# A change to a kernel

A Trainium2 kernel in Tile for eight cores. Each change is traced through the code before it is run; then its result is given, and at the end why.

## The inputs

From the reference program:

~~~python
D_MODEL = 1024
BATCH = 1
SEQ = 1024
DEPTH = 1
GRID_W = 64
CTX_LEN = 256
N_MIXERS = 2
N_MOD = 6
NORM_EPS = 1e-6
NA_HEADS = 16
NA_HEAD_DIM = D_MODEL // NA_HEADS
NA_WIN_H = 8
NA_WIN_W = 16
HY_FILTER_WIDTH = 64
HY_EMB_DIM = 33
HY_BANDS = (HY_EMB_DIM - 1) // 2
HY_SHORT_WIDTH = 3
HY_DECAY_TARGET = 1e-2
HY_SHORT_DECAY_PCT = 0.3
HY_LONG_DECAY_PCT = 1.5
D_FF = 2816
FFN_CONV_WIDTH = 3
kernel_name = 'hybrid_na_hyena_diffusion_block'
~~~

The reference program's inputs, by name, type and shape, before any split over the cores:

~~~text
x: bfloat16 [1, 1024, 1024]
c: bfloat16 [1, 1024]
ctx: bfloat16 [1, 256, 1024]
c_ctx: bfloat16 [1024]
l0_w_mod: bfloat16 [1024, 6144]
l0_b_mod: bfloat16 [6144]
l0_norm1: bfloat16 [1024]
l0_norm2: bfloat16 [1024]
l0_na_w_qkv: bfloat16 [1024, 3072]
l0_na_q_gain: bfloat16 [64]
l0_na_k_gain: bfloat16 [64]
l0_na_rpb: bfloat16 [16, 15, 31]
l0_na_w_o: bfloat16 [1024, 1024]
l0_ffn_w_up: bfloat16 [1024, 5632]
l0_ffn_conv_w: bfloat16 [3, 2816]
l0_ffn_conv_b: bfloat16 [2816]
l0_ffn_w_down: bfloat16 [2816, 1024]
l1_w_mod: bfloat16 [1024, 6144]
l1_b_mod: bfloat16 [6144]
l1_norm1: bfloat16 [1024]
l1_norm2: bfloat16 [1024]
l1_hy_w_in: bfloat16 [1024, 3072]
l1_hy_b_in: bfloat16 [3072]
l1_hy_short_w: bfloat16 [3, 3072]
l1_hy_short_b: bfloat16 [3072]
l1_hy_f_w1: bfloat16 [33, 64]
l1_hy_f_b1: bfloat16 [64]
l1_hy_f_w2: bfloat16 [64, 64]
l1_hy_f_b2: bfloat16 [64]
l1_hy_f_w3: bfloat16 [64, 64]
l1_hy_f_b3: bfloat16 [64]
l1_hy_f_wout: bfloat16 [64, 2048]
l1_hy_f_freq: bfloat16 [64]
l1_hy_d_bias: bfloat16 [1024]
l1_hy_w_out: bfloat16 [1024, 1024]
l1_hy_b_out: bfloat16 [1024]
l1_ffn_w_up: bfloat16 [1024, 5632]
l1_ffn_conv_w: bfloat16 [3, 2816]
l1_ffn_conv_b: bfloat16 [2816]
l1_ffn_w_down: bfloat16 [2816, 1024]
~~~

## The kernel

This version passes the check below. Parts that the changes do not touch are left out, as marked.

~~~python
import numpy as np
import ml_dtypes
from concourse import act_sets, mybir
import concourse.bass as bass
F32 = mybir.dt.float32
BF = mybir.dt.bfloat16
H16 = mybir.dt.float16
ALU = mybir.AluOpType
AF = mybir.ActivationFunctionType
AX = mybir.AxisListType
ET = mybir.EngineType
G8 = [list(range(8))]
CORES = ("core_a", "core_b", "hbm")
D = 1024
KC0 = [0, 8, 24, 40]
NKC = [23, 31, 31, 24]
KR0 = [0, 4]
NKR = [11, 12]
MSK = {0: 0, 1: 1, 2: 1, 3: 2}
NEG = 1.0e30
EPS = 1e-6
def input_shard_spec():
    return {
        "c": (None, CORES),
        "c_ctx": (CORES,),
        "l0_w_mod": (CORES, None),
        "l0_na_rpb": (CORES, None, None),
        "l0_ffn_conv_w": (None, CORES),
        "l0_ffn_conv_b": (CORES,),
    }
def _masks():
    m = np.zeros((128, 6, 12 * 31), np.float32)
    for g in range(2):
# ... lines 34 to 41 stand in the diff
                kc = KC0[j] + np.arange(nc_)
                ok = ((kr >= r0) & (kr < r0 + 8))[:, None] & ((kc >= c0) & (kc < c0 + 16))[None, :]
                m[p, g * 3 + q3, : nk * nc_] = np.where(ok, 0.0, NEG).reshape(-1)
    return m.astype(ml_dtypes.bfloat16)
def kernel(tc, ins, outs):
    nc = tc.nc
    import contextlib
    with contextlib.ExitStack() as es:
        cp = es.enter_context(tc.tile_pool(name="const", bufs=1))
        wp = es.enter_context(tc.tile_pool(name="work", bufs=2))
        pp = es.enter_context(tc.tile_pool(name="psum", bufs=2, space=bass.MemoryType.PSUM))
        def T(shape, dt, name, tag=None):
            return cp.tile(shape, dt, name=name, tag=tag or name)
        es.enter_context(tc.manual_schedule(engines={ET.PE, ET.Activation, ET.DVE, ET.SP}))
        def mm_tile():
            return pp.tile([128, 512], F32, tag="mm", name="mm")
        def tp_tile():
            return pp.tile([128, 1024], H16, tag="tp", name="tp")
        def s_tile():
            return pp.tile([128, 1024], F32, tag="S", name="S")
        DEP = mybir.DependencyInfo(mybir.DependencyClass.Sync, mybir.DependencyReason.DATA)
# ... lines 63 to 122 stand in the diff
                for h in range(2):
# ... lines 124 to 166 stand in the diff
        cvr = T([4, 352], BF, "cvr")
        nc.sync.dma_start(out=cvr[0:3, :], in_=ins["l0_ffn_conv_w"][:, :])
        nc.sync.dma_start(out=cvr[3:4, :], in_=ins["l0_ffn_conv_b"][:].unsqueeze(0))
# ... lines 170 to 200 stand in the diff
        nc.vector.tensor_copy(vecT[:], vps2[:, 0:32])
# ... lines 202 to 207 stand in the diff
        nc.vector.tensor_reduce(m1s[:].rearrange("p k c -> p (k c)"), m1all[:].rearrange("p r f -> p f r"), AX.X, ALU.add)
# ... lines 209 to 333 stand in the diff
        nc.vector.tensor_tensor(qkg[:], gT32[:, 0:1], gT32[:, 1:2], ALU.mult)
# ... lines 335 to 357 stand in the diff
        m2s = T([128, 32], F32, "m2s")
        b2T = T([128, 32], F32, "b2T")
        md = {}
        def mod2():
            mps = mm_tile()
            for ch in range(32):
                nc.tensor.matmul(mps[:, ch:ch + 1], wm2[:, ch * 128:(ch + 1) * 128], sc[:, 0:1], start=True, stop=True)
            md["m2"] = nc.vector.tensor_copy(m2[:], mps[:, 0:32])
            with tc.collective(replica_groups=G8, shared_outs=[m2all[:]], sems=1) as cc:
                (rs,) = cc.sems
                n = cc.remote_dma_broadcast_einops(m2all[:], m2[:], remote_sem=rs, repeat="R p f -> S p R f")
                cc.wait_inc(rs, n, acquire=[m2all[:]])
        def mod2_b():
            tpb = pp.tile([128, 1024], BF, tag="tp", name="tpb")
            nc.tensor.transpose(tpb[:, 0:32], b2[:], identb[0:32, 0:32])
            nc.vector.tensor_copy(b2T[:], tpb[:, 0:32])
            nc.vector.tensor_reduce(m2s[:], m2all[:].rearrange("p r f -> p f r"), AX.X, ALU.add)
            nc.vector.tensor_tensor(m2s[:], m2s[:], b2T[:], ALU.add)
# ... lines 376 to 383 stand in the diff
            for k in range(8):
                nc.tensor.transpose(tpb[:, k * 128:(k + 1) * 128], xo[:, k * 128:(k + 1) * 128], identb[:])
            nc.vector.tensor_copy(xoT[:], tpb[:].rearrange("p (k r) -> p k r", k=8))
        wo = T([128, 8, D], BF, "wo", "wo")
        wup = T([128, 8, 2, 352], BF, "wup")
        wdA = T([128, 3, 3, D], BF, "wdA", "big1")
        wdB = T([128, 3, 3, D], BF, "wdB")
        wdC = T([128, 3, D], BF, "wdC", "wqkv")
        wdD = T([128, 3, D], BF, "wdD", "wdD")
        wdn = [wdB[:, 0], wdB[:, 1], wdB[:, 2], wdD[:], wdA[:, 0], wdA[:, 1], wdA[:, 2], wdC[:]]
        def load_wo():
            for i in range(4):
                after(nc.sync.dma_start(out=wo[:, 2 * i:2 * i + 2, :], in_=ins["l0_na_w_o"].rearrange("(k p) f -> p k f", p=128)[:, 2 * i:2 * i + 2, :]), md["m2"])
        def load_wup():
# ... lines 398 to 404 stand in the diff
        kT3 = kT[:, 0:1024].rearrange("p (r c) -> p r c", c=64)
        oTs = [T([128, 8, 64], H16, f"oTs{g}") for g in range(2)]
        oTr = [T([128, 8, 64], H16, f"oTr{g}") for g in range(2)]
        units = [(g, j, h) for g in range(2) for j in range(4) for h in range(2)]
        st = {}
        def geo(u):
            g, j, h = units[u]
            nr, ncl = NKR[g], NKC[j]
            n = 256 + nr * ncl
            nb0 = min(nr, 256 // ncl)
            off = 256 - nb0 * ncl
            chunks = [(0, 128), (128, 128)]
            for i in range(3):
                chunks.append((256 + 4 * i * ncl, min(4, nr - 4 * i) * ncl))
            return g, j, h, nr, ncl, n, nb0, off, chunks
        def at_s(p):
            Ss = [s_tile(), s_tile()]
            for piece in range(3):
                for hh in range(2):
# ... lines 424 to 430 stand in the diff
                        nc.tensor.matmul(S[:, off + 256:512], lhs, kT3[hp, KR0[g]:KR0[g] + nb0, KC0[j]:KC0[j] + ncl], start=True, stop=True)
                    elif nr > nb0:
                        nc.tensor.matmul(S[:, 512:512 + (nr - nb0) * ncl], lhs, kT3[hp, KR0[g] + nb0:KR0[g] + nr, KC0[j]:KC0[j] + ncl], start=True, stop=True)
            for hh in range(2):
                u = 2 * p + hh
                g, j, h, nr, ncl, n, nb0, off, chunks = geo(u)
                sb = wp.tile([128, 640], F32, tag="sb", name="sb", bufs=2)
                mx = wp.tile([128, 1], F32, tag="mx", name="mx", bufs=4)
                nc.vector.tensor_tensor_reduce(sb[:, 0:n], Ss[hh][:, off:off + n], Bt[g, MSK[j], h][:], 1.0, 3.0e38, ALU.add, ALU.min, mx[:])
                P = Pst[u % 4]
                st["exp", u] = nc.scalar.activation(P[:, 0:n], sb[:, 0:n], AF.Exp, bias=mx[:, 0:1], scale=-1.0)
                st[u] = P
        def at_t(u):
            g, j, h, nr, ncl, n, nb0, off, chunks = geo(u)
            P = st[u]
            tp = tp_tile()
            for ci, (c0, w) in enumerate(chunks):
                nc.tensor.transpose(tp[:, ci * 128:(ci + 1) * 128], P[:, c0:c0 + 128], ident)
            PT = wp.tile([128, 640], H16, tag="PT", name="PT", bufs=4)
            if u % 4 == 3:
                nc.scalar.copy(PT[:], tp[:, 0:640])
            else:
                nc.vector.tensor_copy(PT[:], tp[:, 0:640])
            st[u] = PT
        def at_v(u):
            g, j, h, nr, ncl, n, nb0, off, chunks = geo(u)
            PT = st[u]
            if h == 0:
                st["o", g, j] = mm_tile()
            ops = st["o", g, j]
            o = ops[:, h * 65:(h + 1) * 65]
            for ci, (c0, w) in enumerate(chunks):
                rhs = vctx[:, ci, h, :] if ci < 2 else V2[0:w, KR0[g] // 4 + ci - 2, j, h * 65:(h + 1) * 65]
                nc.tensor.matmul(o, PT[0:w, ci * 128:(ci + 1) * 128], rhs, start=(ci == 0), stop=(ci == 4))
            if h == 1:
                o3 = ops[:, 0:130].rearrange("p (h d) -> p h d", h=2)
                rc = wp.tile([128, 2, 1], F32, tag="rc", name="rc")
                nc.vector.reciprocal(rc[:], o3[:, :, 64:65])
                on = wp.tile([128, 2, 64], H16, tag="on", name="on")
                nc.vector.tensor_tensor(on[:], o3[:, :, 0:64], rc[:].broadcast_to([128, 2, 64]), ALU.mult)
                st["on", g, j] = on
# ... lines 472 to 478 stand in the diff
                (rs,) = cc.sems
                n = cc.remote_dma_broadcast_einops(oTr[g][:], oTs[g][:], remote_sem=rs, rearrange="R P S F -> S P R F")
                cc.wait_inc(rs, n, acquire=[oTr[g][:]])
        x1T = [T([128, 8, 64], F32, f"x1T{g}") for g in range(2)]
        h2 = [T([128, 8, 64], H16, f"h2_{g}") for g in range(2)]
        h2t = T([128, 2, 8, 512], H16, "h2t", "xin")
        h2all = [h2t[:, g] for g in range(2)]
        def oproj_a(g, half):
            if half == 0:
                st["sq", g] = wp.tile([128, 8, 64], BF, tag="w2", name="sq2", bufs=4)
                st["xA", g] = wp.tile([128, 8, 64], F32, tag="w2", name="x1A", bufs=4)
            ps3 = mm_tile()[:, 0:256].rearrange("p (j r) -> p j r", j=4)
            x1 = x1T[g]
            hs = slice(4 * half, 4 * half + 4)
            for j in range(4):
                for s in range(8):
                    jj = 4 * half + j
                    nc.tensor.matmul(ps3[:, j, :], wo[:, s, jj * 128:(jj + 1) * 128], oTr[g][:, s, :], start=(s == 0), stop=(s == 7))
            for j in range(4):
                jj = 4 * half + j
                nc.vector.scalar_tensor_tensor(x1[:, jj, :], ps3[:, j, :], G1[:, jj:jj + 1], xoT[:, jj, g * 64:(g + 1) * 64], ALU.mult, ALU.add)
            nc.scalar.activation(st["sq", g][:, hs, :], x1[:, hs, :], AF.Square)
            nc.gpsimd.tensor_tensor(st["xA", g][:, hs, :], x1[:, hs, :], A2[:, hs].unsqueeze(2).broadcast_to([128, 4, 64]), ALU.mult)
        def oproj_b(g):
            pn = st["pn", g] = mm_tile()
            for j in range(8):
                nc.tensor.matmul(pn[0:64, 0:1], st["sq", g][:, j, :], ones[:], start=(j == 0), stop=(j == 7))
            r2 = st["r2", g] = wp.tile([64, 1], F32, tag="r2", name="r2")
            nc.vector.tensor_scalar(r2[:], pn[0:64, 0:1], 1.0 / D, EPS, ALU.mult, ALU.add)
            nc.gpsimd.tensor_tensor(r2[:], r2[:], mhalf[0:64, 0:1], ALU.pow)
        def oproj_c(g):
            pn = st["pn", g]
            nc.tensor.matmul(pn[:, 64:128], st["r2", g][:, 0:1].broadcast_to([64, 128]), identf[:], start=True, stop=True)
            xr = wp.tile([128, 8, 64], F32, tag="w2", name="xr", bufs=4)
            nc.vector.tensor_tensor(xr[:], st["xA", g][:], pn[:, 64:128].unsqueeze(1).broadcast_to([128, 8, 64]), ALU.mult)
            nc.vector.tensor_tensor(h2[g][:], xr[:], SH2.unsqueeze(2).broadcast_to([128, 8, 64]), ALU.add)
            with tc.collective(replica_groups=G8, shared_outs=[h2all[g]], sems=1) as cc:
                (rs,) = cc.sems
                n = cc.remote_dma_broadcast_einops(h2all[g], h2[g][:].rearrange("p k r -> p (k r)"), remote_sem=rs, repeat="R p f -> S p R f")
                cc.wait_inc(rs, n, acquire=[h2all[g]])
        gT = [T([128, 3, 512], BF, f"gT{g}", ("mk", "gT1")[g]) for g in range(2)]
        gTr = [T([128, 8, 3, 64], BF, f"gTr{g}", f"wm{g + 1}") for g in range(2)]
# ... lines 521 to 528 left out
        def up_mm(g, t, i):
            hv = h2all[g].rearrange("p s (k r) -> p s k r", k=8)
            n = 128 if t < 2 else 96
            if i == 1:
                st["up", t] = s_tile()
            o = st["up", t][0:n, 512 * (1 - i):512 * (2 - i)]
            for k in range(8):
                nc.tensor.matmul(o, wup[:, k, i, t * 128:t * 128 + n], hv[:, :, k, :], start=(k == 0), stop=(k == 7))
        def up_ev(g, t):
            n = 128 if t < 2 else 96
            ps = st["up", t]
            pg, pa = ps[0:n, 0:512], ps[0:n, 512:1024]
            tt = wp.tile([128, 512], F32, tag="w2", name="tt", bufs=4)
            tv = tt[0:n, :]
            first = nc.scalar.activation(tv, pg, AF.Identity, bias=CB[0:n, t:t + 1], scale=CW[0:n, t, 1:2])
            nc.vector.scalar_tensor_tensor(tv[:, 1:512], pg[:, 0:511], CW[0:n, t, 0:1], tv[:, 1:512], ALU.mult, ALU.add)
            nc.vector.scalar_tensor_tensor(tv[:, 0:511], pg[:, 1:512], CW[0:n, t, 2:3], tv[:, 0:511], ALU.mult, ALU.add)
# ... lines 546 to 549 left out
            else:
                nc.vector.scalar_tensor_tensor(tv[:, 0:1], edge[0:n, t, 2:3], CW[0:n, t, 0:1], tv[:, 0:1], ALU.mult, ALU.add)
            ge = wp.tile([128, 512], F32, tag="w2", name="ge", bufs=4)
            nc.scalar.activation(ge[0:n, :], tv, AF.Gelu)
            m = 511 if g == 0 else 512
            nc.vector.tensor_tensor(gT[g][0:n, t, 0:m], pa[:, 0:m], ge[0:n, 0:m], ALU.mult)
            return first
        def up_edge():
            hv = h2all[1].rearrange("p s (k r) -> p s k r", k=8)
            pe = mm_tile()
            for t in range(3):
                n = 128 if t < 2 else 96
                for k in range(8):
                    nc.tensor.matmul(pe[0:n, t:t + 1], wup[:, k, 1, t * 128:t * 128 + n], hv[:, 0, k, 0:1], start=(k == 0), stop=(k == 7))
            nc.vector.tensor_copy(edge[:, 0:2, 3], pe[:, 0:2])
            nc.vector.tensor_copy(edge[0:96, 2, 3:4], pe[0:96, 2:3])
            e = wp.tile([128, 3], F32, tag="e", name="e")
            nc.vector.tensor_tensor(e[:], edge[:, :, 3], CW[:, :, 2], ALU.mult)
            nc.vector.tensor_tensor(e[:], e[:], edge[:, :, 0], ALU.add)
            e2 = wp.tile([128, 3], F32, tag="e2", name="e2")
            nc.scalar.activation(e2[:], e[:], AF.Gelu)
            nc.vector.tensor_tensor(gT[0][:, :, 511], e2[:], edge[:, :, 1], ALU.mult)
        def exchange_g(g):
            with tc.collective(replica_groups=G8, shared_outs=[gTr[g][:]], sems=1) as cc:
                (rs,) = cc.sems
                n = cc.remote_dma_broadcast_einops(gTr[g][:], gT[g][:].rearrange("p t (s f) -> p t s f", s=8), remote_sem=rs,
                                                   rearrange="R P t S F -> S P R t F")
                cc.wait_inc(rs, n, acquire=[gTr[g][:]])
        fin = [T([64, D], BF, f"fin{g}", ("xo", "Tall")[g]) for g in range(2)]
        finr = [T([64, 8, D], BF, f"finr{g}", ("wo", "xin")[g]) for g in range(2)]
        def down(g, parts):
            for j0, nj in parts:
                ps = mm_tile()
                ps3 = ps[:, 0:nj * 64].rearrange("p (j r) -> p j r", j=nj)
# ... lines 584 to 592 left out
                ob = wp.tile([128, nj, 64], BF, tag="w2", name="ob", bufs=4)
                for j in range(nj):
                    jj = j0 + j
                    nc.vector.scalar_tensor_tensor(ob[:, j, :], ps3[:, j, :], G2[:, jj:jj + 1], x1T[g][:, jj, :], ALU.mult, ALU.add)
# ... lines 597 to 599 left out
        def finish():
            if not pend:
                return
            g, j0, nj, ob = pend.pop()
            w = nj * 128
            tp = pp.tile([64, 1024], BF, tag="tp", name="tpo")
            for j in range(nj):
                nc.tensor.transpose(tp[:, j * 128:(j + 1) * 128], ob[:, j, :], identb[:])
            c0 = j0 * 128
            fs = fin[g][:, c0:c0 + w]
            nc.vector.tensor_copy(fs, tp[:, 0:w])
            ff = finr[g][:].rearrange("p s d -> p (s d)")[:, finpos[g]:finpos[g] + 8 * w]
            finpos[g] += 8 * w
            fr = ff.rearrange("p (s d) -> p s d", s=8)
            with tc.collective(replica_groups=G8, shared_outs=[fr], sems=1) as cc:
                (rs,) = cc.sems
                n = cc.remote_dma_broadcast_einops(fr, fs, remote_sem=rs, repeat="R p f -> S p R f")
                cc.wait_inc(rs, n, acquire=[fr])
            nc.sync.dma_start(out=outs[0][0, g * 512:(g + 1) * 512, c0:c0 + w].rearrange("(s p) d -> p s d", p=64), in_=fr)
        NP = len(units) // 2
        def attn_step(i):
            if i < NP:
                at_s(i)
            if 0 <= i - 1 < NP:
                at_t(2 * i - 2)
                at_t(2 * i - 1)
            if 0 <= i - 2 < NP:
                at_v(2 * i - 4)
                at_v(2 * i - 3)
            if 0 <= i - 3 < NP:
# ... lines 630 to 660 stand in the diff
                oproj_a(0, 0)
            if i == 8:
                oproj_a(0, 1)
            if i == 9:
                oproj_b(0)
                oproj_c(0)
        exchange_o(1)
        wps = s_tile()
        for i in range(16):
            nc.tensor.matmul(wps[:, 0:256], ident, idf[:], start=True, stop=True)
        nc.scalar.activation(warm[:], warm[:], AF.Gelu)
        oproj_a(1, 0)
        oproj_a(1, 1)
        up_mm(0, 0, 1)
        up_mm(0, 0, 0)
        oproj_b(1)
        f0 = up_ev(0, 0)
        up_mm(0, 1, 1)
        oproj_c(1)
        up_mm(0, 1, 0)
        for s in range(3, 6):
            load_wdn(s, f0)
        up_ev(0, 1)
        up(0, 2)
        up_edge()
        exchange_g(0)
        f1 = up(1, 0)
        for s in range(6, 8):
# ... lines 689 to 695 left out
~~~

## The check

Each version is built for the chip and then run in the instruction-level simulator with its race detector on. The run must end, and the outputs must be finite and agree with the reference within bounds. A version can fail by a data race, a semaphore race, a deadlock, NaN or inf, wrong values, a read of memory that it has not written, or a refusal by the build. The simulator fills memory that was never written with NaN and refuses most reads of bytes that still belong to an earlier tile. Tile gives a tile its slot at its first write; tiles of one tag take their slots in the order in which the code first writes them, while other ready work may be reordered; a deadlock over slots is found when the kernel is built.

## Change 1, to the kernel above

~~~diff
--- before.py
+++ after.py
@@ -34,8 +34,8 @@
         for q3, j in ((0, 0), (1, 1), (2, 3)):
             nk, nc_ = NKR[g], NKC[j]
             for p in range(128):
-                qr = 8 * g + 7 - p // 16
-                qc = 16 * j + 15 - p % 16
+                qr = 8 * g + p // 16
+                qc = 16 * j + p % 16
                 r0 = min(max(qr - 4, 0), 8)
                 c0 = min(max(qc - 8, 0), 48)
                 kr = KR0[g] + np.arange(nk)
@@ -63,60 +63,69 @@
         def after(inst, other):
             tc.add_manual_dep(inst.ins, other.ins.name, DEP, reason="prefetch order")
         craw = T([128, 2], BF, "craw")
-        nc.sync.dma_start(out=craw[:, 0:1], in_=ins["c"][0].unsqueeze(1))
+        nc.scalar.dma_start(out=craw[:, 0:1], in_=ins["c"][0].unsqueeze(1))
         nc.scalar.dma_start(out=craw[:, 1:2], in_=ins["c_ctx"][:].unsqueeze(1))
+        wm1 = T([128, 2048], BF, "wm1", "wm1")
+        nc.scalar.dma_start(out=wm1[:], in_=ins["l0_w_mod"][:, 0:2048])
+        pid = nc.sync.partition_id()
+        xo = T([128, D], BF, "xo")
+        for hf in range(2):
+            nc.sync.dma_start(out=xo[hf * 64:(hf + 1) * 64, :], in_=ins["x"][0, bass.ds(pid * 64 + hf * 512, 64), :])
+        idf_d = nc.inline_tensor(np.concatenate([np.eye(128), np.eye(128)[::-1]], axis=1).astype(np.float16), name="ident_h")
+        idf = T([128, 256], H16, "idf")
+        nc.sync.dma_start(out=idf[:], in_=idf_d[:])
+        ident, flip = idf[:, 0:128], idf[:, 128:256]
+        xc = T([32, D], BF, "xc")
+        nc.sync.dma_start(out=xc[:], in_=ins["ctx"][0, bass.ds(pid * 32, 32), :])
+        wqkv = T([128, 8, 384], BF, "wqkv", "wqkv")
+        wq_src = ins["l0_na_w_qkv"].rearrange("(k p) f -> p k f", p=128)
+        def load_w(i):
+            return nc.sync.dma_start(out=wqkv[:, :, i * 128:(i + 1) * 128], in_=wq_src[:, :, bass.ds(pid * 128 + i * 1024, 128)])
+        load_w(1)
         identb_d = nc.inline_tensor(np.eye(128).astype(ml_dtypes.bfloat16), name="ident_b")
         identb = T([128, 128], BF, "identb")
-        nc.scalar.dma_start(out=identb[:], in_=identb_d[:])
-        wm1 = T([128, 2048], BF, "wm1", "wm1")
-        nc.sync.dma_start(out=wm1[:], in_=ins["l0_w_mod"][:, 0:2048])
+        nc.sync.dma_start(out=identb[:], in_=identb_d[:])
         vec = T([32, 128], BF, "vec")
         nc.sync.dma_start(out=vec[0:16, :], in_=ins["l0_b_mod"][0:2048].rearrange("(a b) -> a b", b=128))
         nc.sync.dma_start(out=vec[16:24, :], in_=ins["l0_norm1"][:].rearrange("(a b) -> a b", b=128))
         nc.sync.dma_start(out=vec[24:32, :], in_=ins["l0_norm2"][:].rearrange("(a b) -> a b", b=128))
-        xin = T([128, 10, D], BF, "xin", "xin")
-        xsrc = ins["x"][0].rearrange("(t p) d -> p t d", p=128)
-        def load_x(t):
-            return nc.sync.dma_start(out=xin[:, t:t + 2, :], in_=xsrc[:, t:t + 2, :])
-        load_x(0)
-        idf_d = nc.inline_tensor(np.concatenate([np.eye(128), np.eye(128)[::-1]], axis=1).astype(np.float16), name="ident_h")
-        idf = T([128, 256], H16, "idf")
-        nc.sync.dma_start(out=idf[:], in_=idf_d[:])
-        ident, flip = idf[:, 0:128], idf[:, 128:256]
         zt = T([1, 1240], BF, "zt")
         nc.gpsimd.memset(zt[:], 0.0)
         NPAD = 155
         tab = nc.dram_tensor("rpb_tab", [1, 1240], BF)
         nc.sync.dma_start(out=zt[0:1, NPAD:NPAD + 930], in_=ins["l0_na_rpb"].rearrange("h a b -> (h a b)").unsqueeze(0))
-        pid = nc.sync.partition_id()
-        wqkv = T([128, 8, 384], BF, "wqkv", "wqkv")
-        wq_src = ins["l0_na_w_qkv"].rearrange("(k p) f -> p k f", p=128)
-        def load_w(i):
-            return nc.sync.dma_start(out=wqkv[:, :, i * 128:(i + 1) * 128], in_=wq_src[:, :, bass.ds(pid * 128 + i * 1024, 128)])
         wz = T([128, 512], BF, "wz", "wdD")
         nc.gpsimd.memset(wz[:], 0.0)
         wps = s_tile()
         def fill(n):
             for i in range(n):
                 nc.tensor.matmul(wps[:, 0:512], wz[:, 0:128], wz[:], start=True, stop=True)
-        fill(5)
-        Pst = [T([128, 640], H16, f"P{i}") for i in range(4)]
-        for i in range(4):
-            nc.gpsimd.memset(Pst[i][:], 0.0)
+        fill(3)
         warm = T([128, 1], F32, "warm")
         nc.vector.memset(warm[:], 1.0)
         nc.scalar.add_instruction(mybir.InstLoadActFuncSet(name=nc.get_next_instruction_name(), act_func_set_id=[a.name for a in act_sets.SETS].index("natural_log_exp_and_others"), engine=ET.Activation, ins=[], outs=[]))
         nc.scalar.activation(warm[:], warm[:], AF.Ln)
         ones = T([128, 1], BF, "ones")
         nc.vector.memset(ones[:], 1.0)
+        blk = T([128, 128], BF, "blk")
+        nc.vector.memset(blk[:], 0.0)
+        for h in range(2):
+            nc.vector.memset(blk[64 * h:64 * h + 64, 64 * h:64 * h + 64], 1.0)
         mhalf = T([128, 1], F32, "mhalf")
         nc.vector.memset(mhalf[:], -0.5)
         epsc = T([128, 1], F32, "epsc")
         nc.vector.memset(epsc[:], EPS)
-        vsb = T([128, 8, 2, 65], H16, "vsb")
-        nc.vector.memset(vsb[:, :, :, 64:65], 1.0)
+        gT32 = T([128, 14], F32, "gT32")
+        nc.vector.memset(gT32[:], 0.0)
         vctx = T([128, 2, 2, 65], H16, "vctx")
         nc.vector.memset(vctx[:, :, :, 64:65], 1.0)
+        V2 = T([128, 4, 4, 130], H16, "V2")
+        nc.gpsimd.memset(V2[:], 1.0)
+        VW = T([128, 2, 4, 256], H16, "VW")
+        nc.gpsimd.memset(VW[:], 0.0)
+        Pst = [T([128, 640], H16, f"P{i}") for i in range(4)]
+        for i in range(4):
+            nc.gpsimd.memset(Pst[i][:], 0.0)
         Bt = {}
         for g in range(2):
             for q3, j in ((0, 0), (1, 1), (2, 3)):
@@ -124,43 +133,63 @@
                     Bt[g, q3, h] = T([128, 256 + NKR[g] * NKC[j]], BF, f"B{g}{q3}{h}")
                     nc.gpsimd.memset(Bt[g, q3, h][:, 0:256], 0.0)
         def rsqrt(out, in_, n):
-            nc.scalar.activation(out, in_, AF.Ln, bias=epsc[:, 0:1], scale=1.0 / n)
+            nc.scalar.activation(out, in_, AF.Ln, bias=epsc[0:out.shape[0], 0:1], scale=1.0 / n)
             nc.scalar.activation(out, out, AF.Exp, scale=-0.5)
+        ss = T([128, 2], F32, "ss")
+        rstd = T([128, 2], F32, "rstd")
         ce = T([128, 2], F32, "ce")
         nc.scalar.activation(ce[:], craw[:], AF.Exp, scale=-1.0)
         nc.vector.tensor_scalar(ce[:], ce[:], 1.0, None, ALU.add)
         nc.vector.reciprocal(ce[:], ce[:])
         sc = T([128, 2], H16, "sc")
         nc.vector.tensor_tensor(sc[:], craw[:], ce[:], ALU.mult)
+        junk = wp.tile([128, D], BF, tag="w2", name="junk", bufs=4)
+        nc.scalar.activation(junk[:], xo[:], AF.Square, accum_out=ss[:, 0:1])
+        rsqrt(rstd[:, 0:1], ss[:, 0:1], D)
+        xh = wp.tile([128, D], H16, tag="w2", name="xh", bufs=4)
+        nc.vector.tensor_scalar(xh[:], xo[:], rstd[:, 0:1], None, ALU.mult)
+        tp = tp_tile()
+        for k in range(8):
+            nc.tensor.transpose(tp[:, k * 128:(k + 1) * 128], xh[:, k * 128:(k + 1) * 128], ident)
         mps = mm_tile()
         for ch in range(16):
             nc.tensor.matmul(mps[:, ch * 2:ch * 2 + 2], wm1[:, ch * 128:(ch + 1) * 128], sc[:], start=True, stop=True)
-        fill(3)
+        hown = [T([128, 8, 64], H16, f"hown{i}") for i in range(2)] + [T([128, 8, 32], H16, "hown2")]
+        hbig = T([128, 20 * 512], H16, "hbig", "big1")
+        hall = [hbig[:, 0:4096].rearrange("p (s f) -> p s f", s=8), hbig[:, 4096:8192].rearrange("p (s f) -> p s f", s=8),
+                hbig[:, 8192:10240].rearrange("p (s f) -> p s f", s=8)]
+        def gather_h(i):
+            with tc.collective(replica_groups=G8, shared_outs=[hall[i]], sems=1) as cc:
+                (rs,) = cc.sems
+                n = cc.remote_dma_broadcast_einops(hall[i], hown[i][:].rearrange("p k r -> p (k r)"), remote_sem=rs, repeat="R p f -> S p R f")
+                cc.wait_inc(rs, n, acquire=[hall[i]])
         m1 = T([128, 32], F32, "m1")
+        tpv = tp[:].rearrange("p (k r) -> p k r", k=8)
+        nc.vector.tensor_copy(hown[0][:], tpv[:, :, 0:64])
+        gather_h(0)
         m1done = nc.vector.tensor_copy(m1[:], mps[:, 0:32])
         m1all = T([128, 8, 32], F32, "m1all", "mall")
         with tc.collective(replica_groups=G8, shared_outs=[m1all[:]], sems=1) as cc:
             (rs,) = cc.sems
             n = cc.remote_dma_broadcast_einops(m1all[:], m1[:], remote_sem=rs, repeat="R p f -> S p R f")
             cc.wait_inc(rs, n, acquire=[m1all[:]])
-        after(load_w(2), m1done)
-        for t in (2, 4, 6):
-            load_x(t)
+        nc.vector.tensor_copy(hown[1][:], tpv[:, :, 64:128])
+        gather_h(1)
+        fill(6)
         nc.sync.dma_start(out=tab[:, :], in_=zt[:])
-        load_w(0)
-        load_w(1)
-        TL = 520
+        TL = 480
         Tall = T([128, 2, TL], BF, "Tall")
         for h in range(2):
             nc.sync.dma_start(
                 out=Tall[:, h, :],
                 in_=bass.AP(tensor=tab, offset=NPAD + h * 465 - 132, ap=[[31, 8], [1, 16], [1, TL]]),
             )
+        after(load_w(2), m1done)
+        load_w(0)
         gk = T([2, 128], BF, "gk")
         for i, nm in enumerate(("l0_na_q_gain", "l0_na_k_gain")):
             nc.sync.dma_start(out=gk[i:i + 1, :].rearrange("o (h d) -> o h d", h=2),
                               in_=ins[nm][:].unsqueeze(0).unsqueeze(0).broadcast_to([1, 2, 64]))
-        nc.sync.dma_start(out=xin[:, 8:10, :], in_=ins["ctx"][0].rearrange("(t p) d -> p t d", p=128))
         mk_d = nc.inline_tensor(_masks(), name="na_masks")
         mk = T([128, 6, 372], BF, "mk")
         nc.sync.dma_start(out=mk[:], in_=mk_d[:])
@@ -170,31 +199,13 @@
         identf_d = nc.inline_tensor(np.eye(64).astype(np.float32), name="ident_f")
         identf = T([64, 64], F32, "identf")
         nc.sync.dma_start(out=identf[:], in_=identf_d[:])
-        wm2 = T([128, 4096], BF, "wm2", "wm2")
-        b2 = T([32, 128], BF, "b2")
-        xo = T([128, D], BF, "xo")
-        for i in range(2):
-            nc.sync.dma_start(out=wm2[:, 2048 * i:2048 * i + 2048], in_=ins["l0_w_mod"][:, 2048 + 2048 * i:4096 + 2048 * i])
-        nc.sync.dma_start(out=b2[:], in_=ins["l0_b_mod"][2048:6144].rearrange("(a b) -> a b", b=128))
-        for hf in range(2):
-            nc.sync.dma_start(out=xo[hf * 64:(hf + 1) * 64, :], in_=ins["x"][0, bass.ds(pid * 64 + hf * 512, 64), :])
-        xT = T([128, 8, 1280], BF, "xT", "big1")
-        ss = T([128, 10], F32, "ss")
-        rstd = T([128, 10], F32, "rstd")
-        def x_tile(t):
-            tp = pp.tile([128, 1024], BF, tag="tp", name="tpx")
-            for k in range(8):
-                nc.tensor.transpose(tp[:, k * 128:(k + 1) * 128], xin[:, t, k * 128:(k + 1) * 128], identb[:])
-            nc.vector.tensor_copy(xT[:, :, t * 128:(t + 1) * 128], tp[:].rearrange("p (k r) -> p k r", k=8))
-        def x_stat(t):
-            junk = wp.tile([128, D], BF, tag="w2", name="junk", bufs=4)
-            nc.scalar.activation(junk[:], xin[:, t, :], AF.Square, accum_out=ss[:, t:t + 1])
-        def x_rstd(t0, t1):
-            rsqrt(rstd[:, t0:t1], ss[:, t0:t1], D)
-        for t in range(4):
-            x_stat(t)
-        x_rstd(0, 4)
-        x_tile(0)
+        nc.scalar.activation(junk[0:32, :], xc[:], AF.Square, accum_out=ss[0:32, 1:2])
+        rsqrt(rstd[0:32, 1:2], ss[0:32, 1:2], D)
+        xch = wp.tile([32, D], H16, tag="w2", name="xch", bufs=4)
+        nc.vector.tensor_scalar(xch[:], xc[:], rstd[0:32, 1:2], None, ALU.mult)
+        tpc = tp_tile()
+        for k in range(8):
+            nc.tensor.transpose(tpc[:, k * 32:(k + 1) * 32], xch[:, k * 128:(k + 1) * 128], ident[0:32, 0:32])
         vps2 = pp.tile([128, 64], BF, tag="mm", name="vps2")
         nc.tensor.transpose(vps2[:, 0:32], vec[:], identb[0:32, 0:32])
         vecT = T([128, 32], F32, "vecT")
@@ -202,6 +213,7 @@
         N1, N2 = vecT[:, 16:24], vecT[:, 24:32]
         b1p = T([128, 8], F32, "b1p")
         nc.vector.tensor_scalar(b1p[:], vecT[:, 8:16], 1.0, None, ALU.add)
+        fill(6)
         A1 = T([128, 8, 2], F32, "A1")
         SH1 = T([128, 8, 2], H16, "SH1")
         m1s = T([128, 16, 2], F32, "m1s")
@@ -209,125 +221,103 @@
         nc.vector.tensor_tensor(A1[:], m1s[:, 8:16, :], b1p[:].unsqueeze(2).broadcast_to([128, 8, 2]), ALU.add)
         nc.vector.tensor_tensor(A1[:], A1[:], N1.unsqueeze(2).broadcast_to([128, 8, 2]), ALU.mult)
         nc.vector.tensor_tensor(SH1[:], m1s[:, 0:8, :], vecT[:, 0:8].unsqueeze(2).broadcast_to([128, 8, 2]), ALU.add)
-        x_tile(1)
-        fill(3)
         wx = T([128, 8, 384], H16, "wx")
-        wc = T([128, 8, 256], H16, "wc")
-        for k in range(8):
-            nc.vector.tensor_scalar(wx[:, k, 256:384], wqkv[:, k, 256:384], A1[:, k, 0:1], None, ALU.mult)
-        brow = [T([128, 384], F32, "brow0"), T([128, 256], F32, "brow1")]
-        bcol = T([128, 6], H16, "bcol")
+        def scale_w(c, nact):
+            cs = slice(c * 128, c * 128 + 128)
+            for k in range(8):
+                if k >= 8 - nact:
+                    nc.scalar.activation(wx[:, k, cs], wqkv[:, k, cs], AF.Identity, scale=A1[:, k, 0:1])
+                else:
+                    nc.vector.tensor_scalar(wx[:, k, cs], wqkv[:, k, cs], A1[:, k, 0:1], None, ALU.mult)
+        bcol = T([128, 4], F32, "bcol")
         def bias_cols(chunks):
             ps = mm_tile()
-            for i in chunks:
+            for c in chunks:
                 for k in range(8):
-                    nc.tensor.matmul(ps[:, 2 * i:2 * i + 2], wqkv[:, k, i * 128:(i + 1) * 128], SH1[:, k, :], start=(k == 0), stop=(k == 7))
-            lo, hi = 2 * chunks[0], 2 * chunks[-1] + 2
-            nc.vector.tensor_copy(bcol[:, lo:hi], ps[:, lo:hi])
-        def bias_row(c, chunks):
-            ps = mm_tile()
-            for i in chunks:
-                nc.tensor.matmul(ps[:, i * 128:(i + 1) * 128], bcol[:, 2 * i + c:2 * i + c + 1].broadcast_to([128, 128]), ident, start=True, stop=True)
-            lo, hi = 128 * chunks[0], 128 * chunks[-1] + 128
-            d = 128 * c
-            nc.vector.tensor_copy(brow[c][:, lo - d:hi - d], ps[:, lo:hi])
-        x_tile(2)
-        fill(2)
-        bias_cols([2])
-        bias_row(0, [2])
-        x_tile(3)
-        def scale_qk(w, t, c, lo):
-            dst, src, sc1 = w[:, t, 0:256], wqkv[:, t, lo:lo + 256], A1[:, t, c:c + 1]
-            if t < 4:
-                nc.vector.tensor_scalar(dst, src, sc1, None, ALU.mult)
-            elif t < 6:
-                nc.scalar.activation(dst, src, AF.Identity, scale=sc1)
-            else:
-                nc.gpsimd.tensor_scalar(dst, src, sc1, None, ALU.mult)
-        def v_tile(t):
-            ps = mm_tile()
-            for k in range(8):
-                nc.tensor.matmul(ps[:, 0:128], xT[:, k, t * 128:(t + 1) * 128], wx[:, k, 256:384], start=(k == 0), stop=(k == 7))
-            nc.vector.scalar_tensor_tensor(vsb[:, t, :, 0:64], ps[:, 0:128].rearrange("p (h d) -> p h d", h=2), rstd[:, t:t + 1],
-                                           brow[0][:, 256:384].rearrange("p (h d) -> p h d", h=2), ALU.mult, ALU.add)
-        for t in range(4, 8):
-            x_stat(t)
-        x_rstd(4, 8)
-        v_tile(0)
-        v_tile(1)
-        for t in range(2, 6):
-            x_tile(t + 2)
-            v_tile(t)
-        v_tile(6)
-        v_tile(7)
-        for t in range(8):
-            scale_qk(wx, t, 0, 0)
-        bias_cols([0, 1])
-        bias_row(0, [0, 1])
-        V2 = T([128, 4, 4, 130], H16, "V2")
-        vs4 = vsb[:].rearrange("p (i e) h d -> p i e (h d)", e=2)
-        for j in range(4):
-            for u in range(2):
-                for e in range(2):
-                    d0 = (e * 2 + u) * NKC[j]
-                    nc.sync.dma_start(out=V2[d0:d0 + NKC[j], :, j, :],
-                                      in_=vs4[u * 64 + KC0[j]:u * 64 + KC0[j] + NKC[j], :, e, :])
+                    nc.tensor.matmul(ps[:, c:c + 1], wqkv[:, k, c * 128:(c + 1) * 128], SH1[:, k, 0:1], start=(k == 0), stop=(k == 7))
+            nc.vector.tensor_copy(bcol[:, chunks[0]:chunks[-1] + 1], ps[:, chunks[0]:chunks[-1] + 1])
+        scale_w(1, 3)
+        hc = wp.tile([128, 8, 32], F32, tag="hc", name="hc", bufs=1)
+        nc.vector.tensor_tensor(hc[:], tpc[:, 0:256].rearrange("p (k r) -> p k r", k=8), A1[:, :, 1:2].broadcast_to([128, 8, 32]), ALU.mult)
+        hcdone = nc.vector.tensor_tensor(hown[2][:], hc[:], SH1[:, :, 1:2].broadcast_to([128, 8, 32]), ALU.add)
+        gather_h(2)
+        bias_cols([1, 2])
+        scale_w(2, 3)
+        scale_w(0, 0)
         qT = T([128, 2, 4, 8, 16], H16, "qT")
         kT = T([128, 1280], H16, "kT")
-        ssq = T([128, 10, 4], F32, "ssq")
-        rq = T([128, 10, 4], F32, "rq")
-        last_qk = {}
-        qps = {}
-        pst, sqs, qks, tpt = {}, {}, {}, {}
-        def nsub(t):
-            return 2 if t >= 8 else 4
-        def qk_mm(t):
-            ps = pst[t] = mm_tile()
-            w = wc if t >= 8 else wx
+        qkd = {}
+        ps_of, sum_of = {}, {}
+        def proj(nm, i):
+            c = "qkv".index(nm)
+            n = 512 if i < 2 else 256
+            if nm == "v":
+                ps = mm_tile()[:, 0:n]
+            else:
+                S = s_tile()
+                ps = S[:, 0:n]
+                sum_of[nm, i] = S[:, 512:512 + n]
+            ps_of[nm, i] = ps
+            hv = hall[i].rearrange("p s (k r) -> p s k r", k=8)
+            w = wx if i < 2 else wqkv
             for k in range(8):
-                nc.tensor.matmul(ps[:, 0:256], xT[:, k, t * 128:(t + 1) * 128], w[:, k, 0:256], start=(k == 0), stop=(k == 7))
-        def qk_a(t):
-            ps = pst[t]
-            ctx = t >= 8
-            ncol = nsub(t) * 64
-            qp = wp.tile([128, 256], F32, tag="qp", name="qp", bufs=4)
-            qps[t] = qp
-            nc.vector.scalar_tensor_tensor(qp[:, 0:ncol], ps[:, 0:ncol], rstd[:, t:t + 1], brow[1 if ctx else 0][:, 0:ncol], ALU.mult, ALU.add)
-            if ctx:
-                nc.vector.scalar_tensor_tensor(vctx[:, t - 8, :, 0:64], ps[:, 128:256].rearrange("p (h d) -> p h d", h=2), rstd[:, t:t + 1],
-                                               brow[1][:, 128:256].rearrange("p (h d) -> p h d", h=2), ALU.mult, ALU.add)
-            sq = sqs[t] = wp.tile([128, 256], F32, tag="sq", name="sq", bufs=2)
-            nc.scalar.activation(sq[:, 0:ncol], qp[:, 0:ncol], AF.Square)
-        def qk_b(t):
-            ns = nsub(t)
-            nc.vector.tensor_reduce(ssq[:, t, 0:ns], sqs[t][:, 0:ns * 64].rearrange("p (s d) -> p s d", d=64), AX.X, ALU.add)
-            rsqrt(rq[:, t, 0:ns], ssq[:, t, 0:ns], 64)
-        def qk_c(t):
-            ns = nsub(t)
-            ncol = ns * 64
-            qk = qks[t] = wp.tile([128, 256], H16, tag="qk", name="qk")
-            nc.vector.tensor_tensor(qk[:, 0:ncol].rearrange("p (s d) -> p s d", d=64), qps[t][:, 0:ncol].rearrange("p (s d) -> p s d", d=64),
-                                    rq[:, t, 0:ns].unsqueeze(2).broadcast_to([128, ns, 64]), ALU.mult)
-        def qk_d(t):
-            qk = qks[t]
+                nc.tensor.matmul(ps, w[:, k, c * 128:(c + 1) * 128], hv[:, :, k, :], start=(k == 0), stop=(k == 7))
+        def qk_sq(nm, i):
+            c = "qkv".index(nm)
+            ps = ps_of[nm, i]
+            n = ps.shape[1]
+            sq = wp.tile([128, 512], BF, tag="sq", name="sq", bufs=2)
+            if i < 2:
+                nc.scalar.activation(sq[:, 0:n], ps, AF.Square, bias=bcol[:, c:c + 1])
+            else:
+                nc.scalar.activation(sq[:, 0:n], ps, AF.Square)
+            qkd["sq", nm, i] = sq
+        def qk_sum(nm, i):
+            n = 512 if i < 2 else 256
+            nc.tensor.matmul(sum_of[nm, i], blk[:], qkd["sq", nm, i][:, 0:n], start=True, stop=True)
+        def qk_fin(nm, i):
+            c = "qkv".index(nm)
+            ps = ps_of[nm, i]
+            n = ps.shape[1]
+            rs = wp.tile([128, 512], F32, tag="w2", name="rs", bufs=4)
+            rsqrt(rs[:, 0:n], sum_of[nm, i], 64)
+            if nm == "q":
+                qn = wp.tile([128, 512], H16, tag="vt", name="qn", bufs=2)
+                nc.vector.scalar_tensor_tensor(qn[:], ps, bcol[:, c:c + 1], rs[:], ALU.add, ALU.mult)
+                qkd["q", i] = nc.vector.tensor_scalar(qT[:, i].rearrange("p j u v -> p u j v"), qn[:].rearrange("p (u j v) -> p u j v", u=8, j=4),
+                                                      qkg[:, 0:1], None, ALU.mult)
+            elif i < 2:
+                qkd["k", i] = nc.vector.scalar_tensor_tensor(kT[:, i * 512:i * 512 + 512], ps, bcol[:, c:c + 1], rs[:], ALU.add, ALU.mult)
+            else:
+                qkd["k", i] = nc.vector.tensor_tensor(kT[:, 1024:1280], ps, rs[:, 0:256], ALU.mult)
+        def v_ev(i):
+            vt = qkd["v", i] = wp.tile([128, 512], H16, tag="vt", name="vt", bufs=2)
+            if i < 2:
+                nc.scalar.activation(vt[:], ps_of["v", i], AF.Identity, bias=bcol[:, 2:3])
+                v3 = vt[:].rearrange("p (r c) -> p r c", c=64)
+                for j in range(4):
+                    nc.vector.tensor_copy(VW[:, i, j, 0:8 * NKC[j]].rearrange("p (r c) -> p r c", r=8), v3[:, :, KC0[j]:KC0[j] + NKC[j]])
+            else:
+                nc.scalar.copy(vt[:, 0:256], ps_of["v", i])
+        def v_tp(i):
             tp = tp_tile()
-            if t < 8:
-                nc.tensor.transpose(tp[:, 0:128], qk[:, 0:128], flip)
-                nc.tensor.transpose(tp[:, 128:256], qk[:, 128:256], ident)
-                u0 = 6 - (2 * t) % 8
-                nc.scalar.activation(qT[:, t // 4, :, u0:u0 + 2, :].rearrange("p j u v -> p u j v"),
-                                     tp[:, 0:128].rearrange("p (u j v) -> p u j v", u=2, j=4), AF.Identity, scale=qkg[:, 0:1])
-                last_qk[t] = nc.scalar.copy(kT[:, t * 128:(t + 1) * 128], tp[:, 128:256])
+            if i < 2:
+                for ii in range(2):
+                    for j in range(4):
+                        b = (ii * 4 + j) * 128
+                        nc.tensor.transpose(tp[:, b:b + 128], VW[:, i, j, 4 * ii * NKC[j]:4 * ii * NKC[j] + 128], ident)
+                for ii in range(2):
+                    nc.vector.tensor_copy(V2[:, 2 * i + ii].rearrange("p j (h d) -> p j h d", h=2)[:, :, :, 0:64],
+                                          tp[:, ii * 512:ii * 512 + 512].rearrange("p (j h d) -> p j h d", j=4, h=2))
             else:
-                nc.tensor.transpose(tp[:, 0:128], qk[:, 0:128], ident)
-                last_qk[t] = nc.scalar.copy(kT[:, t * 128:(t + 1) * 128], tp[:, 0:128])
+                for ci in range(2):
+                    nc.tensor.transpose(tp[:, ci * 128:ci * 128 + 128], qkd["v", i][:, ci * 128:ci * 128 + 128], ident)
+                nc.vector.tensor_copy(vctx[:, :, :, 0:64], tp[:, 0:256].rearrange("p (c h d) -> p c h d", c=2, h=2))
         gp = pp.tile([128, 64], BF, tag="mm", name="gp")
         nc.tensor.transpose(gp[:, 0:2], gk[:], identb[0:2, 0:2])
         for i in range(3):
             n = 128 if i < 2 else 96
             nc.tensor.transpose(gp[0:n, 2 + 4 * i:6 + 4 * i], cvr[:, i * 128:i * 128 + n], identb[0:4, 0:4])
-        gT32 = T([128, 14], F32, "gT32")
-        nc.vector.memset(gT32[:], 0.0)
         nc.vector.tensor_copy(gT32[:, 0:10], gp[:, 0:10])
         nc.vector.tensor_copy(gT32[0:96, 10:14], gp[0:96, 10:14])
         qkg = T([128, 1], F32, "qkg")
@@ -335,23 +325,48 @@
         nc.vector.tensor_scalar(qkg[:], qkg[:], -0.125, None, ALU.mult)
         CW = gT32[:, 2:14].rearrange("p (t w) -> p t w", w=4)
         CB = CW[:, :, 3]
+        Tn = T([128, 2, TL], BF, "Tn")
+        tS = s_tile()
+        for h in range(2):
+            nc.tensor.matmul(tS[:, h * 512:h * 512 + TL], flip, Tall[:, h, :], start=True, stop=True)
+        nc.scalar.copy(Tn[:], tS[:].rearrange("p (h f) -> p h f", h=2)[:, :, 0:TL])
         for (g, q3, h), b in Bt.items():
             j = (0, 1, 3)[q3]
             n = NKR[g] * NKC[j]
             off = 132 + (KR0[g] - 8 * g) * 31 + (KC0[j] - 16 * j)
-            src = Tall[:, h, off:off + NKR[g] * 31].rearrange("p (a b) -> p a b", b=31)[:, :, 0:NKC[j]]
+            src = Tn[:, h, off:off + NKR[g] * 31].rearrange("p (a b) -> p a b", b=31)[:, :, 0:NKC[j]]
             nc.gpsimd.tensor_tensor(b[:, 256:256 + n].rearrange("p (a b) -> p a b", b=NKC[j]),
                                     mk[:, g * 3 + q3, 0:n].rearrange("p (a b) -> p a b", b=NKC[j]), src, ALU.subtract)
-        def prep_ctx(i):
-            if i in (0, 1):
-                x_tile(8 + i)
-            if i in (1, 2):
-                x_stat(7 + i)
-                for t in range(4 * i - 4, 4 * i):
-                    scale_qk(wc, t, 1, 128)
-            if i == 3:
-                x_rstd(8, 10)
-                bias_row(1, [1, 2])
+        fill(4)
+        proj("k", 0)
+        qk_sq("k", 0)
+        bias_cols([0])
+        proj("v", 0)
+        qk_sum("k", 0)
+        qk_fin("k", 0)
+        proj("q", 0)
+        v_ev(0)
+        qk_sq("q", 0)
+        proj("k", 1)
+        qk_sum("q", 0)
+        qk_sq("k", 1)
+        v_tp(0)
+        proj("v", 1)
+        qk_fin("q", 0)
+        qk_sum("k", 1)
+        proj("k", 2)
+        qk_fin("k", 1)
+        qk_sq("k", 2)
+        proj("v", 2)
+        qk_sum("k", 2)
+        qk_fin("k", 2)
+        v_ev(1)
+        v_ev(2)
+        wm2 = T([128, 4096], BF, "wm2", "wm2")
+        b2 = T([32, 128], BF, "b2")
+        for i in range(2):
+            after(nc.sync.dma_start(out=wm2[:, 2048 * i:2048 * i + 2048], in_=ins["l0_w_mod"][:, 2048 + 2048 * i:4096 + 2048 * i]), qkd["k", 0])
+        nc.sync.dma_start(out=b2[:], in_=ins["l0_b_mod"][2048:6144].rearrange("(a b) -> a b", b=128))
         A2 = T([128, 8], F32, "A2")
         m2all = T([128, 8, 32], F32, "m2all", "mall")
         m2 = T([128, 32], F32, "m2")
@@ -376,8 +391,6 @@
             nc.vector.tensor_scalar(A2[:], m2s[:, 16:24], 1.0, None, ALU.add)
             nc.vector.tensor_tensor(A2[:], A2[:], N2, ALU.mult)
         G1, SH2, G2 = m2s[:, 0:8], m2s[:, 8:16], m2s[:, 24:32]
-        order = (0, 1, 2, 3, 4, 5, 8, 9, 6, 7)
-        no = len(order)
         xoT = T([128, 8, 128], BF, "xoT")
         def xo_t():
             tpb = pp.tile([128, 1024], BF, tag="tp", name="tpb")
@@ -398,7 +411,7 @@
             wu_src = ins["l0_ffn_w_up"].rearrange("(k p) f -> p k f", p=128)
             for i in range(2):
                 for kk in range(0, 8, 4):
-                    after(nc.sync.dma_start(out=wup[:, kk:kk + 4, i, :], in_=wu_src[:, kk:kk + 4, bass.ds(pid * 352 + i * 2816, 352)]), last_qk[9])
+                    after(nc.sync.dma_start(out=wup[:, kk:kk + 4, i, :], in_=wu_src[:, kk:kk + 4, bass.ds(pid * 352 + i * 2816, 352)]), qkd["k", 1])
         def load_wdn(s, dep):
             after(nc.sync.dma_start(out=wdn[s][:, 0:2, :], in_=ins["l0_ffn_w_down"][s * 352:s * 352 + 256, :].rearrange("(t p) f -> p t f", p=128)), dep)
             after(nc.sync.dma_start(out=wdn[s][0:96, 2, :], in_=ins["l0_ffn_w_down"][s * 352 + 256:s * 352 + 352, :]), dep)
@@ -424,7 +437,7 @@
                     g, j, h, nr, ncl, n, nb0, off, chunks = geo(2 * p + hh)
                     S = Ss[hh]
                     hp = slice(64 * h, 64 * h + 64)
-                    lhs = qT[hp, g, 3 - j, :, :].rearrange("p u v -> p (u v)")
+                    lhs = qT[hp, g, j, :, :].rearrange("p u v -> p (u v)")
                     if piece == 0:
                         nc.tensor.matmul(S[:, off:off + 256], lhs, kT[hp, 1024:1280], start=True, stop=True)
                     elif piece == 1:
@@ -472,7 +485,7 @@
         def at_n(u):
             g, j, h = units[u]
             tp = tp_tile()
-            nc.tensor.transpose(tp[:, 0:128], st["on", g, j][:].rearrange("p h d -> p (h d)"), flip)
+            nc.tensor.transpose(tp[:, 0:128], st["on", g, j][:].rearrange("p h d -> p (h d)"), ident)
             nc.scalar.copy(oTs[g][:, :, 16 * j:16 * j + 16], tp[:, 0:128].rearrange("p (r c) -> p r c", c=16))
         def exchange_o(g):
             with tc.collective(replica_groups=G8, shared_outs=[oTr[g][:]], sems=1) as cc:
@@ -630,31 +643,24 @@
                 at_n(2 * i - 5)
             if i in (1, 2, 3):
                 load_wdn(i - 1, st["exp", 2 * i])
-        for i in range(no + 4):
-            if 0 <= i - 3 < no:
-                qk_c(order[i - 3])
-            if i < no:
-                qk_mm(order[i])
-            if 0 <= i - 3 < no:
-                qk_d(order[i - 3])
-            if i < no:
-                qk_a(order[i])
-            if 0 <= i - 1 < no:
-                qk_b(order[i - 1])
-            prep_ctx(i)
-            if i == 5:
+        for i in range(NP + 3):
+            attn_step(i)
+            if i == 0:
+                proj("q", 1)
+                qk_sq("q", 1)
+                v_tp(1)
+                v_tp(2)
+                load_wup()
+            if i == 1:
+                qk_sum("q", 1)
+                qk_fin("q", 1)
+            if i == 2:
                 mod2()
-            if i == 8:
+                load_wo()
+            if i == 3:
                 xo_t()
-            if i == 9:
-                load_wo()
-            if i >= 12:
-                attn_step(i - 12)
-            if i == 12:
-                load_wup()
-        mod2_b()
-        for i in range(2, NP + 3):
-            attn_step(i)
+            if i == 4:
+                mod2_b()
             if i == 6:
                 exchange_o(0)
             if i == 7:
~~~

### Trace

1. Hunks in diff order.
 - `_masks`: `qr`, `qc` count forward instead of backward.
 - Head: `xin` and `load_x` go. `xo`, `xc`, `wm1`, `load_w(1)` load early. `blk`, `V2`, `VW`, `gT32` are set early. Ten x tiles become one own tile, and `hown` is gathered into `hbig` (tag `big1`). `TL` falls to 480.
 - Stats and context: `junk`, `xch`, `tpc` on tags `w2` and `tp`.
 - Projection: `scale_w`, `bias_cols`, `proj`, `qk_sq`, `qk_sum`, `qk_fin`, `v_ev`, `v_tp`, on tags `S`, `mm`, `tp`, `sq`, `vt`, `w2`.
 - Table: flipped by a matmul through `tS` (tag `S`) into `Tn`.
 - Straight-line projection sequence, then `wm2` and `b2`. `order` goes and `load_wup` depends on `qkd["k", 1]`.
 - `at_s` reads `qT[hp, g, j]`; `at_n` uses `ident`.
 - Tail loop: attention begins at once, with `proj("q", 1)` in trip 0 and its sum and finish in trip 1.

2. Query order. Does forward order agree in mask, bias, q and output? `qT` is stored by `"p (u j v) -> p u j v"`, so partition p of a score tile is u*16+v, with u = p // 16; the mask uses the same. `Tall` still has row p starting 31 per u and 1 per v, which is the reversed order; `tS` is `flip` times `Tall`, so row p holds row 127-p. `at_n` transposes with `ident`, giving columns u*16+v. The four agree.

3. Table bounds. The last element for h=1 is at 155+465-132+7*31+15+479 = 1199, below 1240. The largest use in `Tn` is 132+11*31 = 473 for g=0, below 480. Each `tS` half starts at column 0 or 512, so it stays in one bank. Closed.

4. V layout. `VW[:, i, j, 0:8 * NKC[j]]` fills at most 248 of 256 columns. The transpose start 4*31 = 124 plus 128 is 252, and the remainder was zeroed by `nc.gpsimd.memset(VW[:], 0.0)`. Result partition (row*NKC + col) of block `2 * i + ii` is what `V2[0:w, KR0[g] // 4 + ci - 2, ...]` reads: blocks 0..2 for g=0 and 1..3 for g=1. The ones column 64 of each head comes from the 1.0 memset, as only `0:64` is overwritten. Closed.

5. Context path. `hown[2]` is scaled by `A1[:, :, 1:2]` and shifted by `SH1[:, :, 1:2]` before the gather, so `w = wx if i < 2 else wqkv` and the absent bias for i=2 agree. For i<2, rstd is applied before the gather, A1 in `wx`, and the shift through `bcol`. `bcol` columns 1 and 2 come from `bias_cols([1, 2])`, column 0 from `bias_cols([0])`, which precedes `qk_sq("q", 0)`. Closed.

6. Tag `vt`, bufs=2. First writes: v0, q0, v1, v2, q1. v1 needs v0 free: its readers are the four `VW` copies in `v_ev(0)`. v2 needs q0's `qn` free: `qk_fin("q", 0)` is earlier. q1 needs v1 free: the copies in `v_ev(1)` are earlier. No cycle.

7. Tag `mm`, bufs=2: mod `mps`, `vps2`, bias 1-2, `gp`, bias 0, v0, v1, v2. The v2 tile takes v0's slot and `v_ev(0)` stands before `proj("v", 2)`. Tag `tp`: the own-row tile, `tpc`, then v_tp(0); `hown[0]` and `hown[1]` copies precede it. Both close. PSUM total is mm 2 + tp 2 + S 2*2 = 8 banks, the whole memory, as the Trainium skill's PSUM page gives 8 banks per partition; no third S slot exists.

8. Tag `S`, bufs=2, before the loop. `wps` takes slot a, `tS` slot b. The last `fill(4)` frees a; `nc.scalar.copy(Tn[:], ...)` frees b. k0 takes a. q0 takes b. k1 takes a, after `qk_fin("k", 0)`. k2 takes b; its predecessor there is q0, finished by `qk_fin("q", 0)`, which precedes `proj("k", 2)`. Every predecessor's last reader stands earlier in the code.

9. Tag `S`, loop trip 0. `attn_step(0)` calls `at_s(0)`: `Ss = [s_tile(), s_tile()]`. The first takes a (after `qk_fin("k", 1)`), the second b (after `qk_fin("k", 2)`). The DVE `tensor_tensor_reduce` frees each. Then `proj("q", 1)` makes another S tile, writing `S[:, 0:512]`, with `sum_of["q", 1]` bound to `S[:, 512:1024]` of the same tile. It takes a. `qk_sq("q", 1)` reads it, but the tile is not finished: `qk_sum` still has to write the upper half and `qk_fin` still has to read both.

10. Loop trip 1. Is q1's tile released before its slot is needed again? The order is `attn_step(i)` and only afterwards `if i == 1: qk_sum("q", 1); qk_fin("q", 1)`. `attn_step(1)` calls `at_s(1)` (NP is 8, so it runs), which needs two S slots. The first new tile takes b, freed by trip 0. The second has only a, held by q1.

11. Can the second tile obtain b instead? Its first write is piece 0, hh=1. The first tile's pieces 1 and 2 come after that in `for piece in range(3): for hh in range(2):`, and the reduce that frees it comes after all three. So b is not free either.

12. Can q1's remaining work go first? `qk_sum("q", 1)` is a PE matmul issued after all of `at_s(1)`, and `tc.manual_schedule(engines={ET.PE, ET.Activation, ET.DVE, ET.SP})` names PE, which keeps that engine in code order. PE therefore stops at piece 0, hh=1, waiting for q1's release, while that release needs a PE matmul queued behind it and `qk_fin`'s ACT and DVE reads after that. This is a closed cycle that depends on no timing. Were PE, Activation and DVE not kept in code order, the cycle would open; that is the one remaining doubt.

13. Remaining places. `wm2` and `b2` are loaded before `mod2` at i=2. `xoT` is filled at i=3 from `xo`, first overwritten by `fin0` much later under the same tag. `h2t` is now the first tile of tag `xin`. `wdA` shares `big1` with `hbig`, whose last read is in `proj("q", 1)`; the loads of `wdn[4]` to `wdn[6]` come after the loop. Nothing earlier than the cycle appears.

14. Weighing. The layout changes agree with one another, and the other pool tags close. The S slot cycle at trip 1 holds on every schedule with PE in code order, and a slot deadlock is found at build, ahead of any simulated value. The forecast is a deadlock over the two `S` slots.

Verdict before the run: it deadlocks (chance of passing: 10 in 100).

### Result

The version deadlocked.

~~~text
concourse.bass_interp.DeadlockException: Deadlock detected!
Tile S_602 (needed by I-604, InstMatmult from kernel.py::442) is waiting for a slot of tag 'S' (without tag= or offset=, a tile's tag is its name) of pool 'psum' (bufs=2); all of that tag's slots are held by S_571, S_601.
If the tiles on a line above must be live at the same time, raise bufs= for their tag or give some of them another tag.
Core 0, ins I-605, InstMatmult from kernel.py::444 deadlocked waiting for instruction I-604, InstMatmult from kernel.py::442 to start in instruction I-605
Core 0, ins I-606, InstMatmult from kernel.py::444 deadlocked waiting for instruction I-605, InstMatmult from kernel.py::444 to start in instruction I-606
Core 0, ins I-606, InstMatmult from kernel.py::444 deadlocked waiting for instruction I-604, InstMatmult from kernel.py::442 to start in instruction I-606
Core 0, ins I-607, InstMatmult from kernel.py::446 deadlocked waiting for instruction I-606, InstMatmult from kernel.py::444 to start in instruction I-607
Core 0, ins I-607, InstMatmult from kernel.py::446 deadlocked waiting for instruction I-605, InstMatmult from kernel.py::444 to start in instruction I-607
Core 0, ins I-608, InstMatmult from kernel.py::446 deadlocked waiting for instruction I-604, InstMatmult from kernel.py::442 to start in instruction I-608
Core 0, ins I-608, InstMatmult from kernel.py::446 deadlocked waiting for instruction I-607, InstMatmult from kernel.py::446 to start in instruction I-608
Core 0, ins I-611, InstCustomDveAnt from kernel.py::452 deadlocked waiting for instruction I-607, InstMatmult from kernel.py::446 to complete in instruction I-611
Core 0, ins I-611, InstCustomDveAnt from kernel.py::452 deadlocked waiting for instruction I-605, InstMatmult from concourse/kerne
~~~

## Trying a fix

Step 12 of the trace found this fault. In the message, S_602 is the second score tile of `at_s(1)`, first written by I-604; the holders are S_571, the unfinished `q1` projection tile, and S_601, the first score tile. The message is cut in the I-611 line.

~~~diff
--- before.py
+++ after.py
@@ -651,8 +651,7 @@
                 v_tp(1)
                 v_tp(2)
-                load_wup()
-            if i == 1:
                 qk_sum("q", 1)
                 qk_fin("q", 1)
+                load_wup()
             if i == 2:
                 mod2()
~~~

The sum matmul and all reads of the `q1` tile now precede `at_s(1)` on PE, ACT and DVE, so its `S` slot is released first. The same tiles are made in the same order: `vt`, `sq` and `w2` gain no earlier conflict, and PSUM stays at eight banks. `qT` for g=1 is complete well before pair 4. The main risk is a value fault or race in the new layout that the build failure hid. Chance of passing: 80 in 100.

The patched version passed the check.

The pass confirms that finishing `q1` in trip 0 lets `at_s(1)` take both `S` slots, and that no second fault showed; the patched version was not run on a chip. The patch cures the fault and keeps the whole change. It gives up running `at_s(1)` ahead of the `q1` sum, which two slots do not allow. Any place after `qk_sq("q", 1)` and before `attn_step(1)` would also serve.

## Why change 1 failed

A tile waits while all of its tag's slots are held, as the message states, and release needs the holder's last use. Before the change the query and key projections took `mm` tiles through `qk_mm`, and the last `fill` on the `S` tile `wps` stood ahead of attention. So `at_s` had both `S` slots to itself. The change moved these projections to `S` and left one open across a trip.

On a chip. The build stops while the instructions are being ordered, so no program exists and nothing reaches a chip.

The trace in hindsight. The forecast was right. Steps 9 to 12 decided it and hold. Recounted: 2 + 2 + 4 banks is 8; `NP` is 16 // 2 = 8; the table's last element is 155 + 465 - 132 + 217 + 15 + 479 = 1199. Step 12 took from `manual_schedule` that PE keeps code order, an inference about the builder; the deadlock agrees with it, and so does the pass once `qk_sum("q", 1)` stands earlier in the code. Steps 2 to 5 concern values, which the failing run did not reach. The patched version has the same lines there and passed.

To carry over. When work is interleaved with a loop that takes every slot of a pool tag, check each tile that stays open across a trip boundary: neither its last use nor anything that use waits for may stand, on an engine that keeps code order, behind an instruction that waits for its slot.
